# A change to a kernel

A Trainium2 kernel in raw Bass. Each change is traced through the code before it is run; then its result is given, and at the end why.

## The inputs

From the reference program:

~~~python
D_MODEL = 1024
BATCH = 1
SEQ = 512
DEPTH = 1
N_BRANCH = 3
MIX_W = D_MODEL // 2
RWKV_HEAD = 64
RWKV_HEADS = MIX_W // RWKV_HEAD
RWKV_DECAY_RANK = 64
RWKV_A_RANK = 64
RWKV_G_RANK = 128
RWKV_GN_EPS = RWKV_HEAD * 1e-5
S5_GROUP = 16
S5_GROUPS = MIX_W // S5_GROUP
S5_STATE = 64
GLA_HEADS = 4
GLA_DV = MIX_W // GLA_HEADS
GLA_DK = GLA_DV // 2
GLA_GATE_RANK = 16
GLA_GATE_NORM = 16.0
GLA_CHUNK = 64
N_MEM = 256
XA_HEADS = 4
XA_HEAD = D_MODEL // XA_HEADS
D_FF = 2816
CONV_W = 3
NORM_EPS = 1e-6
RWKV_SIZES = (MIX_W, MIX_W, MIX_W, RWKV_DECAY_RANK, RWKV_A_RANK, RWKV_G_RANK)
RWKV_COLS = 3 * MIX_W + RWKV_DECAY_RANK + RWKV_A_RANK + RWKV_G_RANK
S5_COLS = MIX_W
GLA_SIZES = (GLA_HEADS * GLA_DK, GLA_HEADS * GLA_DK, MIX_W, GLA_GATE_RANK, MIX_W)
GLA_COLS = 2 * GLA_HEADS * GLA_DK + 2 * MIX_W + GLA_GATE_RANK
GATE_COLS = N_BRANCH * D_MODEL
IN_SIZES = (RWKV_COLS, S5_COLS, GLA_COLS, GATE_COLS)
N_IN = RWKV_COLS + S5_COLS + GLA_COLS + GATE_COLS
DEPTH_2 = 2
def setup_inputs(seed=0):
    out = dict(first_inputs(seed))
    for name, value in second_inputs(seed + 1).items():
        if name != "x":
            out[name + "_2"] = value
    return out
def setup_inputs(seed=0):
    import zlib
    import numpy as np
    out = dict(_drawn_inputs(seed))
    spreads = {}
    factors = {'rw_w_up': 3.807,
     'rw_a0': 4.933,
     'rw_k_k': 8.0,
     'rw_k_a': 8.0,
     'rw_ln_w': 8.0,
     'rw_ln_b': 8.0,
     's5_a_re': 64.0,
     's5_a_im': 40.856,
     's5_b_re': 58.808,
     's5_b_im': 57.624,
     's5_c_re': 58.96,
     's5_c_im': 57.256,
     's5_log_step': 42.312,
     's5_b_glu': 8.0,
     'gla_norm': 8.0,
     'norm_mem': 8.0,
     'norm_xattn': 8.0,
     'norm_ffn': 3.951,
     'ffn_conv_b': 3.916,
     'ctx_2': 4.053,
     'norm_mix_w_2': 3.673,
     'attn_q_norm_2': 8.0,
     'attn_k_norm_2': 8.0,
     'hgrn_out_norm_2': 6.91,
     'norm_ffn_w_2': 3.218}
    for name, (base, spread) in spreads.items():
        noise = np.random.default_rng([zlib.crc32(name.encode()), seed]).standard_normal(out[name].shape)
        drawn = base * np.exp(spread * noise) if base else spread * noise
        out[name] = __import__('jax').numpy.asarray(drawn.astype(out[name].dtype))
    for name, factor in factors.items():
        out[name] = (out[name] * factor).astype(out[name].dtype)
    return out
~~~

## The kernel

This version passes the check below. Parts that the changes do not touch are left out, as marked.

~~~python
import itertools
import math
from contextlib import ExitStack, contextmanager
import numpy as np
import concourse.bass as bass
from concourse import mybir
from concourse.alu_op_type import AluOpType as ALU
F32 = mybir.dt.float32
F32R = mybir.dt.float32r
ACT = mybir.ActivationFunctionType
AX = mybir.AxisListType
P = 128
# ... lines 13 to 62 left out
        self.sem, self.base = sem, 0
    def at(self, k, i=None, per=0):
        return self.base + k if i is None else i * per + (self.base + k)
# ... lines 66 to 69 left out
        self.eng, self.sem, self.n, self.i, self.per = eng, count.sem, count.base, None, 0
# ... lines 71 to 183 left out
class Split:
# ... lines 185 to 188 left out
    def at(self, t, cols, rows=slice(0, P)):
        c = slice(cols.start - self.first, cols.stop - self.first)
        return self.hi[rows, t, c], self.lo[rows, t, c]
    def operand(self, cols):
        return lambda kk: self.at(kk, cols)
def low_part(e, out, x, hi):
    e.eng.tensor_tensor(out, x, hi.bitcast(F32), ALU.subtract).then_inc(e.sem, e.tick())
# ... lines 196 to 207 left out
        before = sum(1 for x in lay.owner[:n % lay.per_slot + 1] if x == name) + (n // lay.per_slot) * len(mine)
        return lay.k.emptied[name].sem, self.value(lay.k.emptied[name].base, len(mine), before)
class Layer:
    def __init__(self, k, section, nslots, tiles, nparts, on, split=False):
# ... lines 212 to 259 left out
    def __init__(self, name, src, width, bank, part=0, scale=None, wait=None):
        self.name, self.src, self.width, self.bank = name, src, width, bank
        self.part, self.scale, self.wait = part, scale, wait
# ... lines 263 to 265 left out
class Normed:
# ... lines 267 to 269 left out
        self.shift, self.on, self.part, self.eps, self.behind = shift, on, part, eps, behind
        self.root, self.scaled = root, scaled
        self.split = isinstance(dst(0), tuple)
    def place(self, k, stack):
# ... lines 274 to 278 left out
        self.rooted, self.made, self.rounded, self.ready = (k.count(f"{self.name}_{x}") for x in (
            "rooted", "scaled", "rounded", "normed"))
# ... lines 281 to 291 left out
    def by_scalar_rounding(self, e, t):
# ... lines 293 to 300 left out
        e.eng.sem_inc(self.rounded.sem, 1)
    def by_scaler(self, e, first_weights=None):
# ... lines 303 to 320 left out
        for t in range(DT + 1):
# ... lines 322 to 326 left out
            if t:
                hi, lo = self.dst(t - 1)
                x = self.scaled[(t - 1) % 2]
                eng.wait_ge(self.rounded.sem, self.rounded.at(t))
                if self.shift is None:
                    low_part(e, lo, x, hi)
                elif self.on == "vector":
                    eng.scalar_tensor_tensor(lo, x, self.shift(t - 1), hi.bitcast(F32), ALU.add, ALU.subtract).then_inc(e.sem, e.tick())
# ... lines 335 to 349 left out
def linear(k, section, parts, evac, nslots=None, kt=DT, tiles=4, on="vector", per=1, beside=None, more=None,
           weights_move=False, keep_free=0, sums=(), norms=(), fetch=None, low_on="vector",
           aside=None, then=None):
    on = [on] * tiles if isinstance(on, str) else on
# ... lines 354 to 360 left out
    rounded, ready = k.count("weights_rounded"), k.count("weights_split")
# ... lines 362 to 372 left out
    with ExitStack() as stack:
# ... lines 374 to 397 left out
        def high(e, place):
            s, i, j = place
            if pieces > 1 and i is None and s == j == 0:
# ... lines 401 to 405 left out
                e.eng.sem_inc(rounded.sem, 1)
# ... lines 407 to 415 left out
            e.eng.sem_inc(rounded.sem, 1)
# ... lines 417 to 419 left out
        def low(e, place):
            s, i, j = place
            b = (s * tiles + j) % 2
            e.eng.wait_ge(rounded.sem, made(rounded, place))
# ... lines 424 to 426 left out
        with k.stage() as (block, ends):
# ... lines 428 to 451 left out
            def _(pe):
                for s, i in lay.walk(lambda: pe.Fori(0, lay.rounds)):
                    parity = (lay.g0 + s) % 2 if split else lay.wait_slot(pe, s, i)
                    for j, part, at_ in lay.accumulators(s, i):
# ... lines 456 to 458 left out
                        if split and part == 0:
# ... lines 460 to 462 left out
                            elif not in_pieces:
                                pe.wait_ge(rounded.sem, made(rounded, (s, i, j)))
# ... lines 465 to 561 left out
def first_block(k, inputs_loaded):
    s = k.arena1
    X = k.X
    k.H = H = Split(k, "normed", L, s, first=CTX)
# ... lines 566 to 624 left out
        ends.update(squared=DT, squares_added=1, squares_summed=1, prepared=1)
# ... lines 626 to 669 left out
def at(buf, t, a=None, b=None):
    a = 0 if a is None else a
    b = buf.shape[2] if b is None else b
    if isinstance(t, int):
        return buf[:, t, a:b]
    return buf[:, bass.ds(t, 1), a:b].rearrange("p a n -> p (a n)")
# ... lines 676 to 712 left out
def rwkv_inputs(k, PR, A, G, KK, LD, GKD, CW, Y, norm_of):
# ... lines 714 to 719 left out
    with ExitStack() as s:
# ... lines 721 to 787 left out
        def by_vector(e, n):
# ... lines 789 to 794 left out
            if 7 <= n < 7 + MT:
# ... lines 796 to 802 left out
                v.tensor_tensor(LD[:, t, :], PR[:, 12 + t, :], LD[:, t, :], ALU.subtract).then_inc(e.sem, e.tick())
# ... lines 804 to 829 left out
def rwkv_chunks(k, PR, B, KK, LX, Y, CW):
# ... lines 831 to 852 left out
    with ExitStack() as s:
# ... lines 854 to 878 left out
        with k.stage() as (block, ends):
# ... lines 880 to 1024 left out
            def _(v):
# ... lines 1026 to 1044 left out
                for i in range(NCK + 1):
                    j, x, y = i - 1, i % 2, (i - 1) % 2
                    prep, state = i < NCK, j >= 0
                    if prep:
# ... lines 1049 to 1052 left out
                        tt(INV[x][:], mask("id64"), N[:], ALU.subtract).then_inc(e.sem, e.tick())
# ... lines 1054 to 1083 left out
                    if prep:
# ... lines 1085 to 1091 left out
                        tt(INV[x][:], INV[x][:], half(3, 0), ALU.subtract).then_inc(e.sem, e.tick())
# ... lines 1093 to 1099 left out
                        tt(INV[x][:], INV[x][:], half(3, 0), ALU.subtract).then_inc(e.sem, e.tick())
# ... lines 1101 to 1186 left out
        S = k.sb("s5_gate", [P, MT, L], s)
# ... lines 1188 to 1198 left out
def s5_states(k, U, Y, s):
# ... lines 1200 to 1215 left out
    with k.stage() as (block, ends):
# ... lines 1217 to 1235 left out
        def _(v):
# ... lines 1237 to 1247 left out
            v.tensor_scalar(w["t1"], w["tau"], RMID, RMID, ALU.add, ALU.subtract).then_inc(e.sem, e.tick())
            v.wait_ge(e.sem, e.now())
            t(w["tau"], w["tau"], w["t1"], ALU.subtract).then_inc(e.sem, e.tick())
# ... lines 1251 to 1271 left out
            for out, x, y, op in (("fre", re, im, ALU.add), ("fim", im, re, ALU.subtract)):
# ... lines 1273 to 1285 left out
        ends.update(small_weights_loaded=48, squashed=2, operands_ready=1)
# ... lines 1287 to 1290 left out
    with k.stage() as (block, ends):
        @block.gpsimd
        def _(g):
            e = k.engine(g, "gpsimd_steps", ends)
            for i in range(ST):
# ... lines 1296 to 1299 left out
                g.tensor_tensor(a, a, RND[:, i % 2], ALU.subtract).then_inc(e.sem, e.tick())
# ... lines 1301 to 1354 left out
        def _(v):
# ... lines 1356 to 1365 left out
            t(SC[:, 0], part[:, 0], SCN[:, 0], ALU.subtract).then_inc(e.sem, e.tick())
            t(SCN[:, 0], SCN[:, 0], part[:, 0], ALU.subtract).then_inc(e.sem, e.tick())
            v.scalar_tensor_tensor(SCN[:, 1], SCN[:, 1], -1.0, part[:, 1], ALU.mult, ALU.subtract).then_inc(e.sem, e.tick())
            v.wait_ge(e.sem, e.now())
            v.sem_inc(folded.sem, 1)
            for i in range(ST):
# ... lines 1372 to 1382 left out
                t(IN[:, 1, :], IN[:, 1, :], TMP[:, 1, :], ALU.subtract).then_inc(e.sem, e.tick())
# ... lines 1384 to 1400 left out
        ends.update(turns_ready=ST, angles_ready=ST, tables_ready=ST, drive_used=ST, products_ready=ST, operands_ready=ST,
                    exps_ready=ST, exps_used=MT, products_taken=1)
def gla(k, Y, GKD):
# ... lines 1404 to 1408 left out
    with ExitStack() as s:
# ... lines 1410 to 1473 left out
        def by_vector(e, n):
# ... lines 1475 to 1494 left out
            if n == 4:
                v.tensor_tensor(chunks(KL), last.rearrange("p t (c n) -> p t c n", n=1).to_broadcast([P, 2, NCK, C]),
                                chunks(GB[:]), ALU.subtract).then_inc(e.sem, e.tick())
# ... lines 1498 to 1618 left out
        ends.update(gla_updates_made=NCK // 2, gla_states_ready=NCK - 1, gla_outputs_made=4, gla_squares_ready=4,
                    gla_squares_summed=4, gla_roots_ready=4)
def cross_attention(k):
    X = k.X
    context_loaded = k.count("context_loaded")
    with ExitStack() as s0:
        H = Split(k, "normed", L, s0, first=CTX)
        with ExitStack() as s:
# ... lines 1627 to 1649 left out
            for h in range(4):
                jobs.append(Job(q=[Q[:, 2 * h + d, :] for d in range(2)], k=[KT[:, 2 * h + d, :] for d in range(2)],
                                keys=MEM, queries=L,
# ... lines 1653 to 1661 left out
class Job:
    def __init__(self, q, k, keys, queries, v, out):
        self.q, self.k, self.keys, self.queries, self.v, self.out = q, k, keys, queries, v, out
def attention(k, jobs, scale):
    units = [(j, qt) for j, job in enumerate(jobs) for qt in range(job.queries // P)]
    last_of = {}
    for u, (j, qt) in enumerate(units):
        last_of[j] = u
    n_units = len(units)
    kmax = max(j.keys for j in jobs)
    qmax = max(j.queries for j in jobs)
# ... lines 1673 to 1676 left out
    scored, maxed, exped, normed, turned, kept_s, kept_v, made, taken = (k.count(x) for x in (
        "scores_ready", "maximum_ready", "exps_ready", "probs_ready", "probs_turned", "turned_kept_scalar",
        "turned_kept_vector", "products_ready", "products_taken"))
    with ExitStack() as s:
# ... lines 1681 to 1683 left out
        parted = k.count("output_parted")
        MX, NM, SM, RS = (k.sb("at_" + x, [P, 2], s) for x in ("max", "bias", "sum", "inverse"))
        with k.stage() as (block, ends):
            def finished(u):
                return units[u][0] if 0 <= u < n_units and last_of[units[u][0]] == u else None
            @block.tensor
            def _(pe):
                def score(u):
                    j, qt = units[u]
# ... lines 1693 to 1702 left out
                def turn(u):
                    job = jobs[units[u][0]]
                    pe.wait_ge(normed.sem, normed.at(u + 1))
# ... lines 1706 to 1712 left out
                def product(j):
# ... lines 1714 to 1717 left out
                    for o in range(len(job.out)):
# ... lines 1719 to 1723 left out
                        ps = k.PS[6 + n % 2][base:base + r.hi.shape[0], 0:job.queries]
                        for c in range(job.keys // P):
                            mm = pe.matmul(ps, job.v[o](c), PT[:, j % 2, c, 0:job.queries], start=(c == 0),
# ... lines 1727 to 1730 left out
                for u in range(n_units + 2):
                    if u + 2 < n_units:
# ... lines 1733 to 1735 left out
                    if u < n_units:
                        turn(u)
            @block.vector
            def _(v):
                e = k.engine(v, "vector_steps", ends)
                def maximum(u):
                    job = jobs[units[u][0]]
# ... lines 1743 to 1752 left out
                def out(j):
                    job = jobs[j]
                    for o in range(len(job.out)):
# ... lines 1756 to 1759 left out
                        ps = k.PS[6 + n % 2][base:base + r.hi.shape[0], 0:job.queries]
                        if n >= 2:
                            v.wait_ge(parted.sem, parted.at(n - 1))
                        v.tensor_copy(OS[base:base + r.hi.shape[0], n % 2, 0:job.queries], ps).then_inc(e.sem, e.tick())
                        v.wait_ge(e.sem, e.now())
                        v.sem_inc(taken.sem, 1)
                def normalise(u):
                    x = slice(u % 2, u % 2 + 1)
                    probs = PB[:, u % 2, 0:jobs[units[u][0]].keys]
# ... lines 1769 to 1771 left out
                    v.tensor_scalar(probs, probs, RS[:, x], None, ALU.mult).then_inc(normed.sem, 1)
                def keep(u):
                    j, qt = units[u]
# ... lines 1775 to 1781 left out
                for u in range(n_units + 3):
                    if u + 1 < n_units:
                        maximum(u + 1)
                    if u < n_units:
                        normalise(u)
                    if 1 <= u <= n_units:
# ... lines 1788 to 1792 left out
            def _(g):
                e = k.engine(g, "gpsimd_steps", ends)
                for n, (j, o) in enumerate(outs):
                    r = jobs[j].out[o]
                    base = r.partition_start
                    x = OS[base:base + r.hi.shape[0], n % 2, 0:jobs[j].queries]
# ... lines 1799 to 1803 left out
                    g.sem_inc(parted.sem, 1)
                ends["gpsimd_steps"] = e.n - k.pool_steps.base
            @block.scalar
            def _(a):
                e = k.engine(a, "scalar_steps", ends)
                def exponentials(u):
                    job = jobs[units[u][0]]
# ... lines 1811 to 1819 left out
                def keep(u):
                    j, qt = units[u]
# ... lines 1822 to 1829 left out
                for u in range(n_units + 1):
                    if u >= 1:
                        keep(u - 1)
                    if u + 1 < n_units:
                        exponentials(u + 1)
                ends["scalar_steps"] = e.n - k.act_steps.base
            ends.update(output_parted=len(outs), scores_ready=n_units, maximum_ready=n_units, exps_ready=n_units, probs_ready=n_units,
                        probs_turned=n_units, turned_kept_scalar=n_units, turned_kept_vector=n_units,
                        products_ready=len(outs), products_taken=len(outs))
def conv_ffn(k):
    X = k.X
    squashed = k.count("squashed")
    with ExitStack() as s:
        U = Split(k, "ffn_hidden", L, s, first=CTX, tiles=FT)
        with ExitStack() as s1:
            H = Split(k, "normed", L, s1, first=CTX)
# ... lines 1846 to 1884 left out
def second_block(k):
# ... lines 1886 to 1906 left out
    def swiglu_latent(up, down, layer):
        with ExitStack() as s1:
            U = Split(k, "ffn_hidden", L, s1, first=CTX, tiles=FT)
            with ExitStack() as s2:
                H = Split(k, "normed", L, s2, first=CTX)
# ... lines 1912 to 1947 left out
    with ExitStack() as s1:
        H = Split(k, "normed", T, s1)
# ... lines 1950 to 1958 left out
    with ExitStack() as s1:
        OH = k.sb("hgrn_out", [P, DT, L], s1)
        with ExitStack() as s2:
            H = Split(k, "normed", T, s2)
# ... lines 1963 to 1975 left out
        both = [H.operand(LAT), H.operand(CTX_)]
# ... lines 1977 to 1994 left out
QUERIES_AHEAD = 4
def pair_attention(k, Q, KH, KL, V, H, scale):
    pairs = [(t, LAT, T) for t in range(DT)] + [(t, CTX_, CTX) for t in range(DT)]
    groups = [(j, qt) for j, (t, cols, keys) in enumerate(pairs) for qt in range((cols.stop - cols.start) // P)]
    units = [(g, p) for g in range(len(groups)) for p in range(2)]
    last_group = {}
    for g, (j, qt) in enumerate(groups):
        last_group[j] = g
    n_units, n_groups, n_pairs = len(units), len(groups), len(pairs)
    scored, maxed, exped, inverted, normed, turned, kept_s, kept_v, multiplied, high_taken, low_taken = (
        k.count(x) for x in ("scores_ready", "maximum_ready", "exps_ready", "sums_inverted", "probs_ready", "probs_turned",
                             "turned_kept_scalar", "turned_kept_vector", "group_multiplied",
                             "output_high_taken", "products_taken"))
    rounded, parted = k.count("queries_rounded"), k.count("queries_parted")
    with ExitStack() as s:
        QS = k.sb("pa_queries", [P, 2 * QUERIES_AHEAD, P], s, F32R)
        PB = k.sb("pa_probs", [P, 3, T], s)
        PT = k.sb("pa_turned", [P, 2, 2, T // P, P], s)
        MX, NM, SM, RS = (k.sb("pa_" + x, [P, 4], s) for x in ("max", "bias", "sum", "inverse"))
        flat = k.BANKS[:].rearrange("p b n -> p (b n)")
        def of(u):
            g, p = units[u]
            j, qt = groups[g]
            t, cols, keys = pairs[j]
            return g, p, j, qt, t, cols, keys
        def queries(u):
            g, p, j, qt, t, cols, keys = of(u)
            return Q[rows(p), t, cols.start + qt * P:cols.start + qt * P + P]
        def split_at(keys):
            n = keys // P
            return n, (n * 2 + 2) // 3 if n > 2 else 1
        def rows(p):
            return slice(64 * p, 64 * p + 64)
        with k.stage() as (block, ends):
            @block.tensor
            def _(pe):
                def score(u):
                    g, p, j, qt, t, cols, keys = of(u)
                    pe.wait_ge(parted.sem, parted.at(u + 1))
                    if u >= 2:
                        pe.wait_ge(exped.sem, exped.at(u - 1))
                    b, kv = 2 * (u % 2), 2 * (t // 4) + p
                    q = QS[:, u % (2 * QUERIES_AHEAD), :]
                    for c in range(0, keys, 512):
                        w = min(512, keys - c)
                        pe.matmul(k.PS[b + c // 512][:, 0:w], q, KH[:, kv, c:c + w], start=True, stop=False)
                        mm = pe.matmul(k.PS[b + c // 512][:, 0:w], q, KL[:, kv, c:c + w], start=False, stop=True)
                    mm.then_inc(scored.sem, 1)
                def turn(u):
                    keys = of(u)[6]
                    n, a = split_at(keys)
                    pe.wait_ge(normed.sem, normed.at(u + 1))
                    if u:
                        pe.wait_ge(kept_s.sem, kept_s.at(u))
                        pe.wait_ge(kept_v.sem, kept_v.at(u))
                    for c in range(n):
                        x = c if c < a else c - a
                        mm = pe.transpose(k.PS[4 + (c >= a)][:, x * P:x * P + P],
                                          PB[:, u % 3, c * P:c * P + P], k.const("ident"))
                    mm.then_inc(turned.sem, 1)
                def multiply(g):
                    j, qt = groups[g]
                    t, cols, keys = pairs[j]
                    pe.wait_ge(kept_s.sem, kept_s.at(2 * g + 2))
                    pe.wait_ge(kept_v.sem, kept_v.at(2 * g + 2))
                    if qt == 0 and j >= 2:
                        pe.wait_ge(high_taken.sem, high_taken.at(j - 1))
                        pe.wait_ge(low_taken.sem, low_taken.at(j - 1))
                    n = keys // P
                    for c in range(n):
                        for p in range(2):
                            kv = 2 * (t // 4) + p
                            mm = pe.matmul(k.PS[6 + j % 2][rows(p), qt * P:qt * P + P], V[:, c, 64 * kv:64 * kv + 64],
                                           PT[:, g % 2, p, c, :], start=(c == 0), stop=(c == n - 1))
                    mm.then_inc(multiplied.sem, 1)
                score(0)
                score(1)
                for u in range(n_units + 3):
                    if u + 2 < n_units:
                        score(u + 2)
                    if u % 2 == 1 and u >= 3 and (u - 3) // 2 < n_groups:
                        multiply((u - 3) // 2)
                    if u < n_units:
                        turn(u)
# ... lines 2079 to 2089 stand in the diff
                    v.wait_ge(scored.sem, scored.at(u + 1))
                    v.tensor_reduce(MX[:, x], flat[:, b * 512:b * 512 + keys], AX.X, ALU.max).then_inc(e.sem, e.tick())
                    v.wait_ge(e.sem, e.now())
                    v.tensor_scalar(NM[:, x], MX[:, x], -scale, None, ALU.mult).then_inc(maxed.sem, 1)
                def invert(u):
                    x = slice(u % 4, u % 4 + 1)
                    v.wait_ge(exped.sem, exped.at(u + 1))
                    v.reciprocal(RS[:, x], SM[:, x]).then_inc(inverted.sem, 1)
                def keep(u):
                    g, p, j, qt, t, cols, keys = of(u)
                    n, a = split_at(keys)
                    v.wait_ge(turned.sem, turned.at(u + 1))
                    if p == 0 and g >= 2:
                        v.wait_ge(multiplied.sem, multiplied.at(g - 1))
                    v.tensor_copy(PT[:, g % 2, p, a:n, :],
                                  k.PS[5][:, 0:(n - a) * P].rearrange("p (c n) -> p c n", n=P)).then_inc(kept_v.sem, 1)
                def low(j):
                    t, cols, keys = pairs[j]
                    hi, lo = H.at(t, cols)
# ... lines 2109 to 2116 stand in the diff
                        maximum(u + 1)
                    if u < n_units:
# ... lines 2119 to 2126 stand in the diff
                            low(groups[g][0])
                v.wait_ge(low_taken.sem, low_taken.at(n_pairs))
# ... lines 2129 to 2135 stand in the diff
                    g.tensor_scalar(probs, probs, RS[:, x], 1.0, ALU.mult, ALU.mult).then_inc(normed.sem, 1)
            @block.scalar
            def _(a):
                e = k.engine(a, "scalar_steps", ends)
                def part(u):
                    p, x = units[u][1], u % (2 * QUERIES_AHEAD)
                    if u >= 2 * QUERIES_AHEAD:
                        a.wait_ge(scored.sem, scored.at(u - 2 * QUERIES_AHEAD + 1))
                    a.activation(QS[rows(p), x, :], queries(u), ACT.Copy).then_inc(rounded.sem, 1)
                def exponentials(u):
                    keys = of(u)[6]
                    b, x = 2 * (u % 2), slice(u % 4, u % 4 + 1)
                    a.wait_ge(maxed.sem, maxed.at(u + 1))
                    if u >= 3:
                        a.wait_ge(turned.sem, turned.at(u - 2))
                    a.activation(PB[:, u % 3, 0:keys], flat[:, b * 512:b * 512 + keys], ACT.Exp, scale=scale, bias=NM[:, x],
                                 accum_out=SM[:, x]).then_inc(e.sem, e.tick())
                    a.wait_ge(e.sem, e.now())
                    a.sem_inc(exped.sem, 1)
                def keep(u):
                    g, p, j, qt, t, cols, keys = of(u)
                    n, c = split_at(keys)
                    a.wait_ge(turned.sem, turned.at(u + 1))
                    if p == 0 and g >= 2:
                        a.wait_ge(multiplied.sem, multiplied.at(g - 1))
                    a.activation(PT[:, g % 2, p, 0:c, :], k.PS[4][:, 0:c * P].rearrange("p (c n) -> p c n", n=P),
                                 ACT.Copy).then_inc(kept_s.sem, 1)
                def high(j):
                    t, cols, keys = pairs[j]
                    a.wait_ge(multiplied.sem, multiplied.at(last_group[j] + 1))
                    a.activation(H.at(t, cols)[0], k.PS[6 + j % 2][:, 0:cols.stop - cols.start],
                                 ACT.Copy).then_inc(high_taken.sem, 1)
                for u in range(QUERIES_AHEAD):
                    part(u)
                exponentials(0)
                for u in range(n_units + 6):
                    if u + 1 < n_units:
                        exponentials(u + 1)
                    if 1 <= u <= n_units:
                        keep(u - 1)
                    if u + QUERIES_AHEAD < n_units:
                        part(u + QUERIES_AHEAD)
                    if u >= 5 and (u - 5) % 2 == 0 and (u - 5) // 2 < n_groups:
                        g = (u - 5) // 2
                        if g == last_group[groups[g][0]]:
                            high(groups[g][0])
                ends["scalar_steps"] = e.n - k.act_steps.base
            ends.update(scores_ready=n_units, maximum_ready=n_units, exps_ready=n_units, sums_inverted=n_units,
                        probs_ready=n_units, probs_turned=n_units, turned_kept_scalar=n_units, turned_kept_vector=n_units,
                        group_multiplied=n_groups, output_high_taken=n_pairs,
                        products_taken=n_pairs, queries_rounded=n_units, queries_parted=n_units)
def heads_norm_rope(k, tiles, KH, KL):
    squared, summed, rooted, normed, swapped, turned = (k.count(x) for x in (
        "squared", "squares_summed", "rooted", "operands_ready", "products_ready", "products_taken"))
    logged, keyed = k.count("logs_ready"), k.count("keys_rounded")
    n = len(tiles)
    with ExitStack() as s:
        SQ = k.sb("hn_squares", [P, 2, 2, T // 2], s)
        RS = k.sb("hn_roots", [P, 2, 2, T // 2], s)
        RT = k.sb("hn_turned", [P, L], s)
        ROPE = k.sb("hn_cos_sin", [P, 2, L], s)
        fetched = k.count("small_weights_loaded")
        with k.stage() as (block, ends):
            @block.sync
            def _(sp):
                sp.dma_start(ROPE[:], k.dram["rope"]).then_inc(fetched.sem, 16)
            ends["small_weights_loaded"] = 16
            def halves(x):
                return x.rearrange("p (a n) -> p a n", a=2)
            @block.scalar
            def _(a):
                e = k.engine(a, "scalar_steps", ends)
                a.preload_act_table_set("natural_log_exp_and_others")
                def square(x):
                    if x >= 2:
                        a.wait_ge(summed.sem, summed.at(x - 1))
                    a.activation(SQ[:, x % 2], halves(tiles[x][0]), ACT.Square).then_inc(e.sem, e.tick())
                    a.wait_ge(e.sem, e.now())
                    a.sem_inc(squared.sem, 1)
                square(0)
                for x in range(n):
# ... lines 2217 to 2220 left out
                    if x >= 2:
                        a.wait_ge(normed.sem, normed.at(x - 1))
# ... lines 2223 to 2240 left out
            def _(pe):
# ... lines 2242 to 2248 left out
                def swap(x):
                    pe.wait_ge(normed.sem, normed.at(x + 1))
# ... lines 2251 to 2259 left out
            def _(v):
# ... lines 2261 to 2272 left out
                for x, (q, gain) in enumerate(tiles):
# ... lines 2274 to 2276 left out
                    v.sem_inc(normed.sem, 1)
                    if x:
                        rope(x - 1)
                    if x in (5, 6):
                        m = x - 5
                        v.wait_ge(keyed.sem, keyed.at(m + 1))
                        for p in range(2):
                            own, other = slice(64 * p, 64 * p + 64), slice(64 - 64 * p, 128 - 64 * p)
                            for r in (own, other):
                                v.tensor_tensor(KL[r, 2 * m + p, :], tiles[m][0][own, :], KH[own, 2 * m + p, :].bitcast(F32),
                                                ALU.subtract).then_inc(e.sem, e.tick())
# ... lines 2288 to 2291 left out
def hgrn(k, H, OH, norm_of):
# ... lines 2293 to 2326 left out
    with ExitStack() as s:
        def sb(name, shape, dtype=F32):
            return k.sb("hg_" + name, shape, s, dtype)
        XF = k.X[:].rearrange("p t n -> p (t n)")
# ... lines 2331 to 2333 left out
        QS = XF[:, x0 + 3 * L:x0 + 4 * L]
# ... lines 2335 to 2360 left out
        with k.stage() as (block, ends):
# ... lines 2362 to 2372 left out
            def _(g):
                e = k.engine(g, "gpsimd_steps", ends)
                def low(wt):
# ... lines 2376 to 2380 left out
                    g.tensor_tensor(out, tile_weights(wt), hi.bitcast(F32), ALU.subtract).then_inc(n["weights_split"].sem, 1)
# ... lines 2382 to 2497 left out
            def _(a):
# ... lines 2499 to 2512 left out
                def keep(h, first, last):
                    if h >= heads:
                        return
                    for x in range(first, last):
# ... lines 2517 to 2530 left out
                        else:
                            if h:
                                a.wait_ge(n["queries_scaled"].sem, n["queries_scaled"].at(2 * h))
                            a.activation(QS, ps, ACT.Copy).then_inc(n["projections_kept"].sem, 1)
# ... lines 2535 to 2597 left out
            def _(v):
                e = k.engine(v, "vector_steps", ends)
                t = v.tensor_tensor
                def lower_bounds():
# ... lines 2602 to 2604 left out
                    t(LT[:, 1, :], l0, LT[:, 0, :], ALU.subtract).then_inc(e.sem, e.tick())
                    v.wait_ge(e.sem, e.now())
                    t(LT[:, 2, :], l1, LT[:, 0, :], ALU.subtract).then_inc(e.sem, e.tick())
# ... lines 2608 to 2632 left out
                def lefts(h):
# ... lines 2634 to 2640 left out
                    for d in range(2):
# ... lines 2642 to 2645 left out
                        if d == 0:
                            v.tensor_copy(q4[:, :, 0, :], l4[:, :, 0, :]).then_inc(e.sem, e.tick())
                            t(q4[:, :, 1:, :], l4[:, :, 1:, :], l4[:, :, 0:NS - 1, SUB - 1:SUB].to_broadcast(
                                [P, LHALF, NS - 1, SUB]), ALU.subtract).then_inc(e.sem, e.tick())
                        else:
                            v.tensor_copy(q4[:, :, NS - 1, :], l4[:, :, NS - 1, :]).then_inc(e.sem, e.tick())
                            t(q4[:, :, 0:NS - 1, :], l4[:, :, 0:NS - 1, :], l4[:, :, 1:, 0:1].to_broadcast(
                                [P, LHALF, NS - 1, SUB]), ALU.subtract).then_inc(e.sem, e.tick())
                        for b in (range(1, NS) if d == 0 else range(NS - 1)):
                            w = slice(0, SUB * (b + 1)) if d == 0 else slice(SUB * b, C)
                            x = SUB * b - 1 if d == 0 else SUB * (b + 1)
                            t(KI[:, d, :, b, w], lat[:, :, x:x + 1].to_broadcast([P, LHALF, w.stop - w.start]),
                              lat[:, :, w], ALU.subtract).then_inc(e.sem, e.tick())
                        x = C - 1 if d == 0 else 0
                        t(halves(KE[:, d, :]), every[:, :, x:x + 1].to_broadcast([P, NHALF, C]), every,
                          ALU.subtract).then_inc(e.sem, e.tick())
# ... lines 2662 to 2682 left out
                def scale_queries(h, d):
# ... lines 2684 to 2686 left out
                    t(QD[:, d, :], QS, QD[:, d, :], ALU.mult).then_inc(e.sem, e.tick())
                    t(QF[:, d, :], QS, QF[:, d, :], ALU.mult).then_inc(e.sem, e.tick())
# ... lines 2689 to 2723 left out
                            v.tensor_scalar(SS[:, d, 0, :], bank(h, ("update", d, 0))[:, 0:P], EC[:, d, c:c + 1], None,
                                            ALU.mult).then_inc(e.sem, e.tick())
# ... lines 2726 to 2908 left out
~~~

## The check

Each version is built for the chip and then run in the instruction-level simulator with its race detector on. The run must end, and the outputs must be finite and agree with the reference within bounds. A version can fail by a data race, a semaphore race, a deadlock, NaN or inf, wrong values, a read of memory that it has not written, or a refusal by the build. The simulator fills memory that was never written with NaN and refuses most reads of bytes that still belong to an earlier tile. The race detector takes semaphore waits and drains, with what follows from them, as order. Queue order serves between TensorE's matmuls and transposes, except in the row-tile case below; on another engine it does not order a compute instruction's write after an earlier compute instruction's read, whatever the distance. It also counts as data races, when nothing orders them, two engines on one PSUM bank and 32-partition quadrant, reads included; two matmuls from different row tiles of one tiling mode into one bank and quadrant; and two Pool instructions in which different Q7 cores both read or both write the same 16 partitions, the cores being counted from each operand's start partition. A wait on an engine's compute instruction covers its earlier compute instructions. Most reads of SBUF or PSUM bytes last written under another tensor's name are refused, padding included.

## Change 1, to the kernel above

~~~diff
--- before.py
+++ after.py
@@ -2079,11 +2079,6 @@
             @block.vector
             def _(v):
                 e = k.engine(v, "vector_steps", ends)
-                def part(u):
-                    p, x = units[u][1], u % (2 * QUERIES_AHEAD)
-                    v.wait_ge(rounded.sem, rounded.at(u + 1))
-                    v.tensor_tensor(QS[rows(1 - p), x, :], queries(u), QS[rows(p), x, :].bitcast(F32),
-                                    ALU.subtract).then_inc(parted.sem, 1)
                 def maximum(u):
                     keys = of(u)[6]
                     b, x = 2 * (u % 2), slice(u % 4, u % 4 + 1)
@@ -2109,8 +2104,6 @@
                     v.wait_ge(high_taken.sem, high_taken.at(j + 1))
                     v.tensor_tensor(lo, k.PS[6 + j % 2][:, 0:cols.stop - cols.start], hi.bitcast(F32),
                                     ALU.subtract).then_inc(low_taken.sem, 1)
-                for u in range(QUERIES_AHEAD):
-                    part(u)
                 maximum(0)
                 for u in range(n_units + 6):
                     if u + 1 < n_units:
@@ -2119,8 +2112,6 @@
                         invert(u)
                     if 1 <= u <= n_units:
                         keep(u - 1)
-                    if u + QUERIES_AHEAD < n_units:
-                        part(u + QUERIES_AHEAD)
                     if u >= 5 and (u - 5) % 2 == 0 and (u - 5) // 2 < n_groups:
                         g = (u - 5) // 2
                         if g == last_group[groups[g][0]]:
@@ -2129,7 +2120,16 @@
                 ends["vector_steps"] = e.n - k.dve_steps.base
             @block.gpsimd
             def _(g):
+                def part(u):
+                    p, x = units[u][1], u % (2 * QUERIES_AHEAD)
+                    g.wait_ge(rounded.sem, rounded.at(u + 1))
+                    g.tensor_tensor(QS[rows(1 - p), x, :], queries(u), QS[rows(p), x, :].bitcast(F32),
+                                    ALU.subtract).then_inc(parted.sem, 1)
+                for u in range(QUERIES_AHEAD):
+                    part(u)
                 for u in range(n_units):
+                    if u and u + QUERIES_AHEAD - 1 < n_units:
+                        part(u + QUERIES_AHEAD - 1)
                     x = slice(u % 4, u % 4 + 1)
                     probs = PB[:, u % 3, 0:of(u)[6]]
                     g.wait_ge(inverted.sem, inverted.at(u + 1))
~~~

### Trace

1. Hunks in order.
- Hunk 1 removes `part` from VectorE, with its `v.wait_ge(rounded.sem, ...)`, the subtract into `QS[rows(1 - p), x, :]` and the `parted` increment.
- Hunks 2 and 3 remove the prologue calls `part(0..3)` and the loop call `part(u + QUERIES_AHEAD)`.
- Hunk 4 puts the same `part` on GpSimd: prologue 0..3, then `part(u + 3)` for u ≥ 1, ahead of the wait on `inverted`. It touches QS (8 slots, F32R), Q, `rounded` and `parted`.

2. Counts. With N = `n_units`, the prologue covers 0..3 and trips u = 1..N−4 cover parts 4..N−1. That gives N increments of `parted`, in unit order, which matches `queries_parted=n_units`.

3. Can the new order form a cycle? At trip u, `part(u+3)` needs `rounded.at(u+4)`.
- ScalarE issues `part(u+3)` at its trip u−1, after `exponentials(u)` and `keep(u-2)`.
- `keep(u-2)` needs `turned.at(u-1)`. `turn(u-2)` needs `normed.at(u-1)`, which Pool raised at trip u−2.
- On TensorE, `turn(u-2)` follows `score(u)`, which needs `parted.at(u+1)`, raised by Pool at trip u−3 or in the prologue.
- Trip 1: part 4 needs ScalarE trip 0, that is `exponentials(1)`, which needs `maximum(1)` and `score(1)`, which needs `parted.at(2)` from the prologue.
- Trip 10: part 13 needs turn 8 and normalisation 8, both earlier.
- Last, trip N−4: part N−1 follows ScalarE trip N−5, which does issue `part(N-1)`.

Every dependence points backwards, so no cycle forms.

4. Is slot reuse in QS ordered? Part 8 rewrites slot 0, which `score(0)` read. ScalarE waits on `scored.at(u - 8 + 1)` before its copy, and Pool waits on `rounded.at(9)`, so Pool's write follows the matmul. ScalarE's overwrite of `QS[rows(p), 0]` follows Pool's read in part 0 through `parted.at(1)`, then `score(0)`, then `scored.at(1)`. Both directions are closed by waits. The high half is written under the name QS before Pool's first read, ordered by `rounded.at(u+1)`.

5. Removed waits. VectorE loses only the `rounded` wait. Its other work (`maximum`, `invert`, `keep`, `low`) carries its own waits on `scored`, `exped`, `turned`, `multiplied` and `high_taken`, and none of it touches QS.

6. Operand legality. All three operands are in SBUF; Q's allocation is left out, but QS is `k.sb`. Both inputs start at `rows(p)`, which meets the same-start rule for `tensor_tensor`. The output starts 64 partitions away. `g.tensor_tensor(out, tile_weights(wt), hi.bitcast(F32), ...)` in `hgrn` is a Pool subtract into a low part, with the definition of `out` left out. The Trainium skill does not say that Pool refuses a shifted output or an F32R output, so no refusal can be derived from the printed lines.

7. Neighbours on Pool: which core touches which partitions? The check counts cores from each operand's start partition. It treats as a race two unordered Pool instructions in which different cores both read, or both write, the same 16 partitions.
- Part 0 (p=0) reads partitions 0..63 on cores 0..3 and writes 64..127 on cores 0..3.
- Part 1 (p=1) reads 64..127 on cores 0..3 and writes 0..63 on cores 0..3.
- Among parts, the same partitions always fall to the same cores, so the prologue is clean.
- `g.tensor_scalar(probs, probs, RS[:, x], ...)` spans 128 partitions, so partitions 64..79 are read and written by core 4.
- Part 2 writes 64..79 from core 0, and part 3 reads them from core 0. The cores differ from those of the normalisation.

The rule is worded on partitions, not on bytes.

8. Is normalisation 0 ordered after parts 2 and 3? Its printed wait is `inverted.at(1)`. That traces back through `exped.at(1)`, `maxed.at(1)`, `scored.at(1)` to `parted.at(1)`, which covers part 0 only. If `maximum(1)` precedes `invert(0)` with its wait on `scored.at(2)`, coverage reaches part 1. Parts 2 and 3 stay unordered, and Pool never waits on `parted`. The Trainium skill, "GPSIMD Engine Reference", states that consecutive Pool instructions are no barrier between Q7 cores.

9. The reverse pair. Part 4 follows normalisation 0 and waits on `rounded.at(5)`, raised at ScalarE trip 0 after `exponentials(1)`. That chain contains no `normed` wait, since `turned` is waited on only for u ≥ 3. Part 4 writes 64..127 from cores 0..3, while normalisation 0 writes them from cores 4..7. In steady state, `rounded.at(u+4)` covers normalisation u−2 but not u−1, so the pair recurs on every trip.

10. Weighing. Counts, slot reuse and deadlock close on printed waits. The cross-core Pool pair lacks an ordering on every schedule, and it is first met at normalisation 0 against parts 2 and 3. A build refusal would come earlier, but it has no printed support. A pass remains possible if the detector also demands overlapping bytes, since QS and PB are distinct. The forecast is a data race between Pool instructions.

Verdict before the run: it fails with a data race (chance of passing: 22 in 100).

### Result

The version failed with a data race.

~~~text
RaceCondition: Serialization hazard (Pool instruction with Q7 core 0 reading SBUF partitions 64-79 then Pool instruction with Q7 core 4 reading SBUF partitions 64-79): the earlier instruction is Pool instruction #164 and engine Pool is only synchronized with Pool instructions through #162 when the current instruction issues; two Q7 cores both reading, or both writing, the same 16 SBUF partitions at the same time can corrupt data and hang the Pool engine (seen on trn2 hardware). Make the Pool engine wait for the earlier instruction's completion before it issues the current one.
Earlier instruction:
I-16350 :  PL TensorTensor wait:S[queries_rounded]>=4 out=[dt.float32r@pa_queries_set+384:[[1024, 64], [1, 128]]] in=[dt.float32@gq_queries_set+393600:[[6144, 64], [1, 128]], dt.float32@pa_queries_set+65920:[[1024, 64], [1, 128]]] op=AluOpType.subtract  update:S[queries_parted]++1
Current instruction:
I-16352 :  PL TensorScalarPtr wait:S[sums_inverted]>=1 out=[dt.float32@pa_probs_set:[[2304, 128], [1, 768]]] in=[dt.float32@pa_probs_set:[[2304, 128], [1, 768]], dt.float32@pa_inverse_set:[[4, 128], [1, 1]], 1] op0=AluOpType.mult reverse0=False op1=AluOpType.mult reverse1=False apply_transpose=False is_tensor_scalar_addr=False is_scalar_tensor_tensor=False is_tensor_tensor_scan=False negate_second_output=False  update:S[probs_ready]++1
~~~

## Trying a fix

Steps 7 and 8 of the trace found it: #164 is `part(3)`, reading 64-79 on core 0; the current instruction is normalisation 0, reading them on core 4, synchronized only through #162, `part(1)`. Step 9's reverse pair needs a wait too. Pool must wait on `parted` and `normed`.

~~~diff
--- before.py
+++ after.py
@@ -2130,7 +2130,9 @@
                 for u in range(n_units):
                     if u and u + QUERIES_AHEAD - 1 < n_units:
+                        g.wait_ge(normed.sem, normed.at(u))
                         part(u + QUERIES_AHEAD - 1)
                     x = slice(u % 4, u % 4 + 1)
                     probs = PB[:, u % 3, 0:of(u)[6]]
+                    g.wait_ge(parted.sem, parted.at(min(u + QUERIES_AHEAD, n_units)))
                     g.wait_ge(inverted.sem, inverted.at(u + 1))
                     g.tensor_scalar(probs, probs, RS[:, x], 1.0, ALU.mult, ALU.mult).then_inc(normed.sem, 1)
~~~

At trip u exactly min(u + 4, `n_units`) parts are issued, and u normalisations precede the new part, so both waits count only increments issued earlier on Pool. No cycle or extra count arises. Every switch between the two core mappings is then ordered in both directions. What remains is a fault hidden behind the first message, perhaps around QS or a left-out stage boundary; the printed waits speak against one. Chance of passing: 88 in 100.

The patched version passed the check.

The run confirms that the two waits close the reported pair and its reverse, though the patched version was not run on a chip. The patch cures the fault: `parted` orders each part before the next normalisation, `normed` the reverse, and neither wait is surplus in kind. No run tested either wait alone. It gives up the overlap of a part with a neighbouring normalisation and keeps `part` on Pool. Reading #162 as `part(1)` is likely, not printed.

## Why change 1 failed

The deciding rule comes from the check and the message: two unordered Pool instructions may not both read, or both write, the same 16 partitions from different cores, counted from each operand's start. Before the change `part` ran on VectorE, and the normalisations, the Pool work left in this stage, all start at partition 0, so each partition kept its core. The message reports corruption and hangs on trn2.

The trace in hindsight. Steps 7 and 8 decided it, and step 9's reverse pair holds.

Step 9's "`turned` is waited on only for u ≥ 3" is false beyond `exponentials`: ScalarE's `keep(0)` waits on `turned.at(1)` at trip 1. That comes after ScalarE's `part(4)`, so the conclusion stands.

Step 8 left "If `maximum(1)` precedes `invert(0)`" open, though VectorE's loop runs `maximum(u + 1)` before `invert(u)`, which gives that order; coverage reaches part 1.

Step 6 rested on left-out lines (Q's allocation, `out` in `hgrn`). The results settle step 10's doubts: the build accepted the shifted F32R output, and the detector needs no overlapping bytes. The patched version's pass also bears out the trace on counts, slot reuse and deadlock.

To carry over. When Pool instructions have operands that start at different partitions, count the cores from each operand's start partition. Where different cores would both read, or both write, the same 16 partitions, check that waits make the later instruction follow the earlier one's completion, whichever of the two comes first and even where the tensors are distinct.
